# A change to a kernel

A Trainium2 kernel in Tile. Each change is traced through the code before it is run; then its result is given, and at the end why.

## The inputs

From the reference program:

~~~python
D_MODEL = 1024
BATCH = 1
SEQ = 1024
DEPTH = 1
CTX_LEN = 256
GRID_W = 64
CHUNK = 64
EPS = 1e-6
GLA_HEADS = 4
GLA_DK = 64
GLA_DV = 128
GLA_INNER = GLA_HEADS * GLA_DV
GLA_RANK = 16
GLA_GATE_NORM = 16.0
SSD_HEADS = 8
SSD_P = 64
SSD_N = 64
SSD_GROUPS = 2
SSD_INNER = SSD_HEADS * SSD_P
SSD_CONV_DIM = SSD_INNER + 2 * SSD_GROUPS * SSD_N
CONV_K = 3
D_MIX = GLA_INNER + SSD_INNER
D_FF = -(-8 * D_MODEL // (3 * 256)) * 256
PROJ_SIZES = (GLA_HEADS * GLA_DK, GLA_HEADS * GLA_DK, GLA_INNER, GLA_INNER, 2 * GLA_RANK,
              SSD_INNER, SSD_CONV_DIM, 2 * SSD_HEADS)
D_IN_PROJ = sum(PROJ_SIZES)
PROJ_SPLITS = tuple(int(s) for s in np.cumsum(PROJ_SIZES)[:-1])
DEPTH_2 = 2
N_META = 16
POOL_WIDTH = D_MODEL // 2
POOL_WINDOWS = (2, 4, 8, 16)
POOL_GROUPS = len(POOL_WINDOWS)
POOL_GROUP_DIM = POOL_WIDTH // POOL_GROUPS
N_HEADS = 8
QK_NOPE_DIM = 64
QK_ROPE_DIM = 32
QK_HEAD_DIM = QK_NOPE_DIM + QK_ROPE_DIM
V_HEAD_DIM = 64
MLA_WIDTH = N_HEADS * V_HEAD_DIM
def setup_inputs(seed=0):
    out = dict(first_inputs(seed))
    for name, value in second_inputs(seed + 1).items():
        if name != "x":
            out[name + "_2"] = value
    return out
def setup_inputs(seed=0):
    import zlib
    import numpy as np
    out = dict(_drawn_inputs(seed))
    spreads = {}
    factors = {'ctx': 2.94,
     'c_ctx': 4.583,
     'conv_b': 5.998,
     'gla_bg_f': 3.611,
     'gla_bg_b': 3.731,
     'meta_tokens_2': 6.7,
     'norm_gain_2': 8.0,
     'pool_scale_2': 8.0,
     'q_a_norm_gain_2': 8.0,
     'kv_a_norm_gain_2': 8.0,
     'w_q_b_2': 3.538,
     'q_norm_gain_2': 8.0,
     'k_norm_gain_2': 8.0}
    for name, (base, spread) in spreads.items():
        noise = np.random.default_rng([zlib.crc32(name.encode()), seed]).standard_normal(out[name].shape)
        drawn = base * np.exp(spread * noise) if base else spread * noise
        out[name] = __import__('jax').numpy.asarray(drawn.astype(out[name].dtype))
    for name, factor in factors.items():
        out[name] = (out[name] * factor).astype(out[name].dtype)
    return out
~~~

## The kernel

This version passes the check below. Parts that the changes do not touch are left out, as marked.

~~~python
from contextlib import ExitStack, contextmanager
from itertools import chain, cycle, islice
import numpy as np
import concourse.bass as bass
import concourse.tile as tile
from concourse import mybir
F32 = mybir.dt.float32
F32R = mybir.dt.float32r
I32 = mybir.dt.int32
BF16 = mybir.dt.bfloat16
U8 = mybir.dt.uint8
AF = mybir.ActivationFunctionType
ALU = mybir.AluOpType
AX = mybir.AxisListType
PSUM = bass.MemoryType.PSUM
DRAM = bass.MemoryType.DRAM
D = 1024
T = 1024
TC = 256
TA = T + TC
NT = T // 128
# ... lines 22 to 26 left out
L2 = T + NM
# ... lines 28 to 30 left out
WINS = tuple((NM + 128 * i, 128) for i in range(NT))
B_U, B_ZP, B_CQ, B_CKV, B_KR, B_ZM, B_GP, B_GM = 0, 512, 1024, 1792, 2048, 2080, 2592, 3616
# ... lines 33 to 35 left out
def _constants():
    j = np.arange(128)[:, None]
    i = np.arange(128)[None, :]
    lv = []
    for b in (32, 16, 8, 4, 2):
        h = b // 2
        lv.append(((j // b) == (i // b)) & ((j % b < h) != (i % b < h)))
    lv.append(j == i)
    lv = [m[:, :64] | m[:, 64:] for m in lv]
# ... lines 45 to 57 left out
    for dr in range(2):
        eq, km = [], []
        for b in GLA_B:
            hb = b // 2
            first = lambda a: a % b < hb
            same = t // b == u // b
            own = same & (first(t) == first(u))
            half = lambda m, s: m[:, ~first(u[0]) if s else first(u[0])]
            eq.append(half(own & ((t >= u) if dr else (t <= u)), 1 - dr))
            km.append(half(own & ((t < u) if dr else (t > u)), dr))
        gm.append(np.concatenate(eq[:4] + km[:4] + eq[4:] + km[4:6] + ([t >= u, t < u] if dr else [t <= u, t > u]), axis=1))
    return {
        "k_gm": np.stack(gm, axis=1).astype(np.float32),
        "k_ident": np.eye(128, dtype=np.float32),
        "k_lvl": np.stack(lv, axis=1).astype(np.float32),
# ... lines 73 to 77 left out
class Builder:
# ... lines 79 to 84 left out
    def sbt(self, shape, dtype=F32, tag=None, bufs=1, name=None, pool=None):
        return (pool or self.sb)(tag or name).tile(list(shape), dtype, tag=tag or name, name=name or tag, bufs=bufs)
# ... lines 87 to 110 left out
        self.sb, self.wp, self.ps, self.pbufs, self.wbufs, self.turn = old
# ... lines 112 to 122 left out
    def pst(self, shape, tag="mm"):
        if tag in self.turn:
            tag = next(self.turn[tag])
        return self.ps[tag].tile(list(shape), F32, tag=tag, name=tag, bufs=self.pbufs[tag])
# ... lines 127 to 130 left out
    def hi(self, out, src, eng="act"):
        nc = self.nc
        if eng == "act":
            nc.scalar.copy(out, src)
# ... lines 135 to 160 left out
    def mm3(self, out, terms, start=True, stop=True):
        nc = self.nc
        n = len(terms)
        for j, (ah, al, bh, bl) in enumerate(terms):
            nc.tensor.matmul(out, ah, bh, start=start and j == 0, stop=False)
            nc.tensor.matmul(out, ah, bl, start=False, stop=False)
            ins = nc.tensor.matmul(out, al, bh, start=False, stop=stop and j == n - 1)
        return ins
# ... lines 169 to 206 left out
    def setup(self):
# ... lines 208 to 211 left out
        rows = lambda a: a.rearrange("(r c) -> r c", c=128)
        self.load(cc[0:8], rows(d["c"][0]))
        self.load(cc[8:16], rows(d["c_ctx"]))
# ... lines 215 to 217 left out
        ps = self.pst([128, 512], tag="ax")
# ... lines 219 to 221 left out
        nc.scalar.mul(self.ct[:, :, 0:2], ps[:, 0:16].rearrange("p (s k) -> p k s", s=2), 0.5)
    def vectors(self):
        nc, d = self.nc, self.d
        rows = lambda a: a.rearrange("(r c) -> r c", c=128)
        v1 = self.sbt([128, 128], name="v1")
        nc.vector.memset(v1, 0.0)
        self.load(v1[0:48], rows(d["b_mod"][0]))
        self.load(v1[48:56], rows(d["norm_mix_pre"][0]))
        self.load(v1[56:62], rows(d["conv_b"][0]))
        self.load(v1[62:64], rows(d["gla_bg_f"][0]))
        self.load(v1[64:66], rows(d["gla_bg_b"][0]))
        self.load(v1[66:120], d["conv_w"][0].rearrange("a b (r c) -> (a b r) c", c=128))
        self.load(v1[120:121], rows(d["gla_norm"][0]))
# ... lines 235 to 239 left out
        ps = self.pst([128, 512], tag="ax")
# ... lines 241 to 249 left out
        vh = self.const([128, 152], 0)
        nc.vector.tensor_scalar(vh, self.vc[:, 0:152], 0.5, None, ALU.mult)
        self.g_glah = vh[:, 120:121]
        self.v2h = vh[:, 128:152]
    def mod01(self):
# ... lines 255 to 257 left out
        bc = lambda a: a.unsqueeze(2).to_broadcast([128, a.shape[1], 2])
        for h in range(2):
# ... lines 260 to 275 left out
            hs = slice(4 * h, 4 * h + 4)
            for g, o in enumerate((self.mS, self.mA)):
                nc.vector.tensor_tensor(o[:, hs], pt[:, :, 32 * g:32 * g + 2], bc(self.bm[:, 8 * g + 4 * h:8 * g + 4 * h + 4]), ALU.add)
            nc.vector.scalar_tensor_tensor(self.mA[:, hs], self.mA[:, hs], 1.0, bc(self.g_pre[:, hs]), ALU.add, ALU.mult)
    def norm_rows(self, src, t0, nt):
# ... lines 281 to 290 left out
        for t, x in enumerate(xs):
# ... lines 292 to 307 left out
    def proj_alloc(self):
        dram = lambda shape, name: self.dr.tile(shape, F32, name=name)
        self.kd = dram([2, 128, TA], "kd")
        self.qd = dram([2, 128, T], "qd")
        self.vd1 = dram([TA // 128, 128, 512], "vd1")
        self.xbc = dram([6, 128, TA], "xbc")
        self.srd = dram([NT, 128, 512], "srd")
        self.szd = dram([4, 128, T], "szd")
        self.gtd = dram([2, TA // 128, 128, 512], "gtd")
        self.og = dram([NT, 128, 512], "ogla")
        self.x1d = dram([NT, 128, D], "x1d")
        self.fad = dram([D_FF // 128, 128, T], "fad")
        self.so = dram([NT, 128, 512], "so")
        self.yd = dram([NT, 128, D], "yd")
# ... lines 322 to 328 left out
    def proj_slices(self, w, hc, hl, evac):
        if hc:
            self.gemm_fm(w, 8, hc, ((0, TC),), lambda ps, c0, n: evac(ps, T, n))
# ... lines 332 to 335 left out
    def proj_lrdt(self, hc, hl):
# ... lines 337 to 345 left out
        for _ in self.proj_slices(self.wsplit(wf, 8, 128), hc, hl, lambda ps, c0, n: nc.scalar.copy(lrdt[:, c0:c0 + n], ps)):
# ... lines 347 to 349 left out
    def proj_copy(self, col, dst, hc, hl, scale=1.0):
        nc = self.nc
        def evac(ps, c0, n):
            o = self.sbt([128, 512], tag="pe", bufs=2, pool=self.pe)
            nc.scalar.mul(o[:, :n], ps, scale)
            self.store(dst[:, c0:c0 + n], o[:, :n])
        yield from self.proj_fm_steps(col, hc, hl, evac)
    def proj_conv(self, i, hc, hl):
        nc = self.nc
        dims = {0: (T // 64, 64), T: (1, TC)}
# ... lines 360 to 364 left out
        def evac(ps, c0, n):
            o = T if c0 >= T else 0
            gw = dims[o][1]
            r0 = (c0 - o) // gw
            nc.scalar.copy(grid[o][:, 1 + r0:1 + r0 + n // gw, 1:1 + gw], ps.rearrange("p (r w) -> p r w", w=gw))
        self.proj_fm(C_X + 128 * i, hc, hl, evac)
        for o, g in grid.items():
# ... lines 372 to 374 left out
            for j, (a, c) in enumerate(taps):
# ... lines 376 to 385 left out
    def proj_tm(self, col, hc, hl, evac):
        for c in range(2):
            w = [self.wload(self.d["w_in"][0, kk * 512:(kk + 1) * 512, col + c * 256:col + (c + 1) * 256], 4, 256) for kk in range(2)]
            for h, t0, nt in ((hl, 0, NT),) + (((hc, NT, TC // 128),) if hc else ()):
# ... lines 390 to 396 left out
    def proj_v(self, hc, hl):
        def evac(ps, t, c):
            o = self.sbt([128, 512], tag="pe", bufs=2, pool=self.pe)
            self.nc.scalar.copy(o[:, :256], ps)
# ... lines 401 to 421 left out
    def front(self, hl):
        d = self.d
        with self.phase("fr", psum=turns(mm="mm pa mm pa", ax="pb pb pc", gt="pd")) as self.fr:
            hc = tuple(self.sbt([128, 8, TC], F32R, name="hc" + x) for x in "hl")
            with self.phase("s1", psum=None):
                self.to_fm_mod(d["ctx"][0], 0, 2, 1, *hc)
                for t0 in range(0, NT, 4):
# ... lines 429 to 444 left out
    def gate_setup(self):
# ... lines 446 to 449 left out
        for i, x in enumerate("fb"):
# ... lines 451 to 455 left out
        nc.gpsimd.memset(self.reset[:, T:T + 1], 0.0)
# ... lines 457 to 461 left out
        for dr, x in enumerate("fb"):
# ... lines 463 to 465 left out
        nc.scalar.activation(self.nea, self.nea, AF.Exp)
        nc.vector.tensor_scalar(self.nea, self.nea, -1.0, None, ALU.mult)
    @staticmethod
    def chunks(a):
        return a[:, 0:T].rearrange("p (c t) -> p c t", t=128)
    def reverse_cum(self, u, c, g):
        nc = self.nc
        nc.vector.tensor_tensor(u, g, c, ALU.subtract)
        uv, tot = self.chunks(u), self.chunks(c)[:, :, 127:128]
        nc.vector.tensor_tensor(uv, uv, tot.to_broadcast(list(uv.shape)), ALU.add)
        nc.vector.tensor_scalar(u[:, T:TA], u[:, T:TA], c[:, TA - 1:TA], None, ALU.add)
    def chunk_rest(self, out, c, dr):
        nc = self.nc
        ov, cv = self.chunks(out), self.chunks(c)
        tot = cv[:, :, 0:1] if dr else cv[:, :, 127:128]
        nc.vector.tensor_tensor(ov, tot.to_broadcast(list(cv.shape)), cv, ALU.subtract)
        tot = c[:, T:T + 1] if dr else c[:, TA - 1:TA]
        nc.vector.tensor_scalar(out[:, T:TA], c[:, T:TA], -1.0, tot, ALU.mult, ALU.add)
    def gla_gates(self, tiles, lrdt):
        nc = self.nc
        xs, es = [], []
        for t0 in tiles:
            x, e = (self.sbt([128, TA], tag=t, bufs=2)[:, 0:1024] for t in ("gx", "ge"))
            for j in range(2):
                ps = self.pst([128, 512], tag="gt")
                nc.tensor.matmul(ps, lrdt[:, (t0 + j) * 128:(t0 + j + 1) * 128], self.wg, start=True, stop=True)
                nc.scalar.copy(x[:, 512 * j:512 * j + 512], ps)
            nc.scalar.activation(e, x, AF.Abs)
            nc.scalar.activation(e, e, AF.Exp, scale=-1.0)
            xs.append(x)
            es.append(e)
            if len(xs) == 2 or t0 == tiles[-1]:
                for z in es:
                    nc.scalar.activation(z, z, AF.Ln, bias=1.0)
                for x, e, t in zip(xs, es, tiles[tiles.index(t0) + 1 - len(xs):]):
                    nc.vector.scalar_tensor_tensor(e, x, 0.0, e, ALU.min, ALU.subtract)
                    h, l = x.bitcast(F32R), e.bitcast(F32R)
                    self.hi(h, e)
                    self.lo(l, e, h)
                    for i, z in enumerate((x, e)):
                        self.store(self.gtd[i, t:t + 2].rearrange("t p c -> p t c"), z.rearrange("p (t c) -> p t c", t=2))
                xs, es = [], []
    def gla_sums(self, out, g, t, dr, c0, n, more=None):
        nc = self.nc
        terms = [(x[:, t, dr], self.gm[:, dr, c0:c0 + n]) for x in g]
        if more is not None:
            terms += [(x[:, more, dr], self.gone) for x in g]
        for i, (a, m) in enumerate(terms):
            nc.tensor.matmul(out, a, m, start=i == 0, stop=i == len(terms) - 1)
    def gla_pair(self, p):
# ... lines 516 to 522 stand in the diff
            nc.scalar.copy(g[i][:, 0, 0, 0:1], self.ones[:, 0:1])
            self.load(g[i].bitcast(F32), self.gtd[i, :, :, p * 256:(p + 1) * 256].rearrange("t p (d c) -> p t d c", d=2))
        self.load(k, self.kd[p])
        self.load(q, self.qd[p])
        self.load(v, self.vd1[:, :, p * 256:(p + 1) * 256].rearrange("t p c -> p t c"))
        kdT = self.sbt([128, TA // 128, 2, 2, 64], tag="kdT")
        qd = [self.sbt([128, T], tag=f"qd{h}") for h in range(2)]
        dec = self.sbt([128, 2, NT], tag="gdec", bufs=2)
        for dr in range(2):
            e2 = self.sbt([128, TA], tag="gE2", bufs=2, pool=self.pg)
            for t0 in range(0, TA // 128, 4):
                m = min(4, TA // 128 - t0)
                ps = self.pst([128, 512], tag="pr")
                for j in range(m):
                    t = t0 + j
                    more = {(0, NT): NT + 1, (1, NT + 1): NT}.get((dr, t))
                    self.gla_sums(ps[:, j * 128:(j + 1) * 128], g, t, dr, GLA_E, 128, more)
                nc.scalar.activation(e2[:, t0 * 128:(t0 + m) * 128], ps[:, :m * 128], AF.Exp, scale=G)
            nc.gpsimd.tensor_tensor(e2, k, e2, ALU.mult)
            for t0 in range(0, TA // 128, 4):
                m = min(4, TA // 128 - t0)
                ps = self.pst([128, 512], tag="pr")
                for j in range(m):
                    nc.tensor.transpose(ps[:, j * 128:(j + 1) * 128], e2[:, (t0 + j) * 128:(t0 + j + 1) * 128], self.ident)
                nc.scalar.copy(kdT[:, t0:t0 + m, :, dr, :], ps[:, :m * 128].rearrange("p (t h k) -> p t h k", h=2, k=64))
        S = self.sbt([128, NT, 2, 128], tag="gS")
        f, bk = slice(0, 64), slice(64, 128)
        lhs = lambda t, h: kdT[:, t, h].rearrange("p d k -> p (d k)")
        vh = lambda t, h: v[:, t, h * 128:(h + 1) * 128]
        ps = self.pst([128, 512], tag="pr")
        for h in range(2):
            for t in range(2):
                nc.tensor.matmul(ps[:, h * 128:(h + 1) * 128], lhs(NT + t, h), vh(NT + t, h), start=t == 0, stop=t == 1)
        pv = ps[:, 0:256].rearrange("p (h v) -> p h v", h=2)
        nc.scalar.copy(S[f, 0], pv[f])
        nc.scalar.copy(S[bk, NT - 1], pv[bk])
        for t0 in range(0, NT, 2):
            ps = self.pst([128, 512], tag="pr")
            for j in range(4):
                ins = nc.tensor.matmul(ps[:, j * 128:(j + 1) * 128], lhs(t0 + j // 2, j % 2), vh(t0 + j // 2, j % 2), start=True, stop=True)
            pv = ps.rearrange("p (t h v) -> p t h v", t=2, h=2)
            n = min(2, NT - 1 - t0)
            nc.scalar.copy(S[f, t0 + 1:t0 + 1 + n], pv[f, 0:n])
# ... lines 566 to 572 stand in the diff
            cs = slice(HC * half, HC * half + HC)
            hs = slice(HC * half * 128, HC * (half + 1) * 128)
            E = []
            for c0, n in GLA_P:
                E.append(self.sbt([128, HC, 2, 512], tag="gE", bufs=2, pool=self.pg))
                for j in range(HC):
                    ps = self.pst([128, 2, 512], tag="lv")
                    for dr in range(2):
                        self.gla_sums(ps[:, dr, 0:n], g, HC * half + j, dr, c0, n)
                    nc.scalar.activation(E[-1][:, j, :, 0:n], ps[:, :, 0:n], AF.Exp, scale=G)
            ch = lambda a: a.rearrange("p (c t) -> p c t", t=128)
            for dr in range(2):
                e1 = E[1][:, :, dr, 320:448]
                for h in range(2):
# ... lines 587 to 635 stand in the diff
            ss = self.sbt([128, 4, 2], tag="gss", bufs=2)
            ps = self.pst([128, 4, 2, 128], tag="lv")
# ... lines 638 to 644 stand in the diff
                for h in range(2):
                    nc.scalar.activation(jk, ps[:, j, h], AF.Square, accum_out=ss[:, j, h:h + 1])
            rr = self.rsq(ss.rearrange("p c h -> p (c h)"), 8, 1.0 / 128, EPS)
            nc.vector.tensor_tensor(y, ps, rr.rearrange("p (c h) -> p c h", h=2).unsqueeze(3).to_broadcast([128, 4, 2, 128]), ALU.mult)
            self.store(self.og[cs, :, p * 256:(p + 1) * 256].rearrange("c p v -> p c v"), y.rearrange("p c h v -> p c (h v)"))
            yield ins
    def gla(self):
        nc = self.nc
        self.lvl = self.sbt([128, 6, 64], U8, name="lvl")
        lv = self.sbt([128, TA], tag="gE2", bufs=2, pool=self.pg)
        self.load(lv[:, :384], self.d["k_lvl"].rearrange("p l i -> p (l i)"))
        nc.vector.tensor_copy(self.lvl, lv[:, :384].rearrange("p (l i) -> p l i", l=6))
        self.gm = self.sbt([128, 2, GLA_E + 128], F32R, name="gm")
        gm = self.sbt([128, NT // 2, 2, 512], tag="gE", bufs=2, pool=self.pg).rearrange("p c d t -> p (c d t)")[:, 0:2 * GLA_E + 256]
        gm = gm.rearrange("p (d c) -> p d c", d=2)
        self.load(gm, self.d["k_gm"])
# ... lines 661 to 671 stand in the diff
        xT = self.sbt([128, TA // 128, 512], name="xT")
        S = self.sbt([128, NT, 8, 64], name="sS")
        with self.phase("sa", psum=turns(ax="pa", md="pc", bt="pd", ic="pb")):
            drive(self.ssd_states(xT, S), chain(islice(fill, 8), self.mod25()), 4.0)
        with self.phase("so", split=True, psum=turns(qk="pc", cf="pd", e="pa", py="pb", pt="pb")):
            drive(self.ssd_out(xT, S), fill, 0.3)
    def ssd_setup(self):
        nc, d = self.nc, self.d
        tri = self.sbt([128, 2, 128], name="trif")
        self.load(tri, d["k_tri"])
        self.tri = self.const([128, 2, 128], 0)
        nc.vector.tensor_copy(self.tri, tri)
        self.trir = self.sbt([128, 2, 128], F32R, name="trir", pool=self.p1)
        nc.vector.tensor_copy(self.trir, tri)
        self.identr = self.sbt([128, 128], F32R, name="identr", pool=self.p1)
        nc.vector.tensor_copy(self.identr, self.ident)
        self.dsk = self.const([128, 4], 1)
        for e in range(2):
            self.load(self.dsk[64 * e:64 * e + 64], d["d_skip"][0].rearrange("(t e) -> e t", e=2)[e].partition_broadcast(64))
        nc.vector.tensor_scalar(self.dsk, self.dsk, 4.0, None, ALU.mult)
        self.gssd = self.const([128, 512], 1)
        self.load(self.gssd, d["ssd_norm"][0].partition_broadcast(128))
        self.cl = self.sbt([128, T], F32R, name="cl", pool=self.p1)
        self.sel = self.const([128, 19], 1)
        self.load(self.sel, d["k_sel"])
        nc.vector.tensor_copy(self.cl, self.sel[:, 16:17].to_broadcast([128, T]))
        self.ecols = self.const([128, TA // 128, 2, 16], 1)
        self.dec = self.const([128, 8, NT], 1)
    def ssd_gates(self, lrdt):
        nc = self.nc
        R = slice(64, 104)
        x = lrdt[R]
        e, u, l = (self.sbt([128, TA], tag=t, bufs=2)[R] for t in ("gx", "ge", "gx"))
        nc.vector.tensor_scalar(x, x, self.dtb[R], None, ALU.add)
        nc.scalar.activation(e, x, AF.Abs)
        nc.scalar.activation(e, e, AF.Exp, scale=-1.0)
        nc.vector.tensor_scalar(u, e, 1.0, None, ALU.add)
        nc.scalar.activation(l, u, AF.Ln)
        nc.vector.tensor_scalar(u, u, -1.0, None, ALU.add)
        nc.vector.tensor_tensor(e, e, u, ALU.subtract)
        nc.vector.tensor_tensor(l, l, e, ALU.add)
        dt = x
        nc.vector.scalar_tensor_tensor(dt, x, 0.0, l, ALU.max, ALU.add)
        a = e
        nc.vector.tensor_scalar(a, dt, self.nea[R], None, ALU.mult)
        c = u
        nc.vector.tensor_tensor_scan(c, self.reset[R], a, 0.0, ALU.mult, ALU.add)
        self.reverse_cum(l[32:40], c[32:40], a[32:40])
        nc.vector.tensor_copy(c[32:40], l[32:40])
        e1 = a
        nc.scalar.activation(e1[:, 0:T], c[:, 0:T], AF.Exp)
# ... lines 723 to 728 left out
        dec = self.sbt([128, NT], name="sdec")[R]
        nc.vector.tensor_copy(dec[0:32], self.chunks(e1)[0:32, :, 127])
        nc.vector.tensor_copy(dec[32:40], self.chunks(e1)[32:40, :, 0])
        self.cd = self.dr.tile([2, 2, 2, 8, T], F32, name="cd")
        self.decd = self.dr.tile([2, 8, NT], F32, name="decd")
        ch = self.sbt([128, T], F32R, tag="sch", bufs=2)[R]
        cl = self.cl[R]
        nc.vector.tensor_copy(ch, c[:, 0:T])
        nc.vector.tensor_tensor(cl, c[:, 0:T], ch.bitcast(F32), ALU.subtract)
        nc.vector.tensor_copy(self.cl[0:40], ch)
        eh = self.sbt([128, T], F32R, tag="sch", bufs=2)[R]
        el = e1[:, 0:T].bitcast(F32R)
        nc.vector.tensor_copy(eh, e1[:, 0:T])
        nc.vector.tensor_tensor(el, e1[:, 0:T], eh.bitcast(F32), ALU.subtract)
        for dr in range(2):
            r = slice(32 * dr, 32 * dr + 8)
            for i, z in enumerate((ch, cl)):
                self.store(self.cd[dr, i, 0], z[r].bitcast(F32))
            for i, z in enumerate((eh, el)):
                self.store(self.cd[dr, i, 1], z[r].bitcast(F32))
            self.store(self.decd[dr], dec[r])
            self.load(self.dec[64 * dr:64 * dr + 64], self.decd[dr].partition_broadcast(64))
        for t in range(TA // 128):
            ps = self.pst([128, 512], tag="gt")
            ts = slice(t * 128, (t + 1) * 128)
            for j, z in enumerate((dt, e2)):
# ... lines 755 to 758 left out
    def ssd_weighted(self, xT, t, j):
        xw = self.sbt([128, 2, 8, 64], tag="xw", bufs=2)
        xv = xT[:, t].rearrange("p (h c) -> p h c", h=8)
        for dr in range(2):
            w = self.ecols[:, t, j, dr * 8:dr * 8 + 8].unsqueeze(2).to_broadcast([128, 8, 64])
            self.nc.gpsimd.tensor_tensor(xw[:, dr], xv, w, ALU.mult)
        return xw
    def ssd_states(self, xT, S):
        nc = self.nc
        NA = TA // 128
        f, bk = slice(0, 64), slice(64, 128)
        for i in range(4):
            xf = self.sbt([128, TA], tag="xf")
            self.load(xf, self.xbc[i])
            for t0 in range(0, NA, 4):
# ... lines 774 to 777 left out
                nc.scalar.copy(xT[:, t0:t0 + m, i * 128:(i + 1) * 128], ps[:, :m * 128].rearrange("p (t c) -> p t c", t=m))
        yield
        def increments(tt):
            out = []
            B = []
            for t in tt:
# ... lines 784 to 789 left out
                nc.scalar.copy(Bd[:, :, 0], pv)
                nc.scalar.copy(Bd[:, :, 1], pv)
                B.append((Bd, self.ssd_weighted(xT, t, 1)))
            for g in range(2):
                ps = self.pst([128, 512], tag="ic")
                for i, (Bd, xw) in enumerate(B):
# ... lines 796 to 799 left out
        for g, pv in enumerate(increments((NT, NT + 1))):
            hs = slice(4 * g, 4 * g + 4)
            nc.scalar.copy(S[f, 0, hs], pv[f, 0])
            nc.scalar.copy(S[bk, NT - 1, hs], pv[bk, 1])
        for t in range(NT):
            for g, pv in enumerate(increments((t,))):
                hs = slice(4 * g, 4 * g + 4)
                if t < NT - 1:
                    nc.scalar.copy(S[f, t + 1, hs], pv[f, 0])
                if t > 0:
                    nc.scalar.copy(S[bk, t - 1, hs], pv[bk, 1])
            if t % 2:
                yield
        for c in range(NT - 1):
            b = NT - 1 - c
            for e, r, i, o in ((nc.vector, f, c, c + 1), (nc.gpsimd, bk, b, b - 1)):
                s = self.sbt([128, 8, 64], tag=f"sst{o < i:d}")
                e.tensor_tensor(s[r], S[r, i], self.dec[r, :, i:i + 1].to_broadcast([64, 8, 64]), ALU.mult)
                e.tensor_tensor(S[r, o], S[r, o], s[r], ALU.add)
        yield
    def ssd_out(self, xT, S):
        nc = self.nc
        crow = [self.sbt([128, 8, 128], F32R, name=f"crow{dr}") for dr in range(2)]
        for dr in range(2):
            nc.vector.tensor_copy(crow[dr], self.sel[:, 8 * dr:8 * dr + 8].unsqueeze(2).to_broadcast([128, 8, 128]))
        esel = self.sbt([128, 2, 128], F32R, name="esel")
        for dr in range(2):
            for e in range(2):
                c = 17 if e == dr else 18
                nc.vector.tensor_copy(esel[:, dr, 64 * e:64 * e + 64], self.sel[:, c:c + 1].to_broadcast([128, 64]))
# ... lines 830 to 832 left out
        for c in range(NT):
# ... lines 834 to 846 left out
            nc.scalar.copy(cb, pc)
            E = {}
            for dr in range(2):
                for g in range(2):
                    ps = self.pst([128, 4, 128], tag="e")
                    nc.tensor.matmul(ps, self.identr, self.trir[:, dr:dr + 1].to_broadcast([128, 4, 128]), start=True, stop=False)
# ... lines 853 to 855 left out
                    nc.vector.tensor_tensor(e, e, cb[:, g:g + 1].to_broadcast([128, 4, 128]), ALU.mult)
# ... lines 857 to 859 left out
            for g in range(2):
# ... lines 861 to 863 left out
                nc.vector.tensor_tensor(CF[:, 4 * g:4 * g + 4], ps, Cd[:, g].unsqueeze(1).to_broadcast([128, 4, 128]), ALU.mult)
            py = self.pst([128, 4, 128], tag="py")
            for hp in range(4):
                for j in range(3):
                    for e in range(2):
                        h = 2 * hp + e
                        a, m = (S[:, c, h], CF[:, h]) if j == 2 else (xd[:, j, h], E[j, h // 4][:, h % 4])
# ... lines 871 to 875 left out
            nc.gpsimd.tensor_tensor(xc, xc, self.dsk.unsqueeze(2).to_broadcast([128, 4, 128]), ALU.mult)
# ... lines 877 to 892 left out
    def mod25(self):
        nc, d = self.nc, self.d
        post = {2: "norm_mix_post", 4: "norm_ffn_pre", 5: "norm_ffn_post"}
        for i0 in (2, 4):
# ... lines 897 to 899 left out
            for j in range(4):
                i, cs = i0 + j // 2, slice(j % 2 * 512, j % 2 * 512 + 512)
# ... lines 902 to 904 left out
            if i0 == 4:
                nc.gpsimd.tensor_scalar(row[0:64], row[0:64], 1.0, 1.0, ALU.mult, ALU.add)
            ps = self.pst([128, 512], tag="md")
            for k in range(8):
                wm = self.sbt([128, 2 * D], tag="wm", bufs=2)
                self.load(wm, d["w_mod"][0, k * 128:(k + 1) * 128, i0 * D:(i0 + 2) * D])
# ... lines 911 to 915 left out
            for j in range(4):
                self.store(self.mrowd[i0 - 2 + j // 2:i0 - 1 + j // 2, j % 2 * 512:j % 2 * 512 + 512], row[32 * j:32 * j + 1])
# ... lines 918 to 921 left out
    def rms_rows(self, parts, key, p=128):
# ... lines 923 to 926 left out
        for i, a in enumerate(parts):
# ... lines 928 to 931 left out
    def to_fm(self, x, p, col, hh, hl):
        nc = self.nc
        for k0 in range(0, 8, 4):
# ... lines 935 to 938 left out
            nc.scalar.copy(oh, ps[:, :, :p])
            nc.vector.tensor_tensor(ol, ps[:, :, :p], oh.bitcast(F32), ALU.subtract)
    def residual(self, x, parts, gate, t):
# ... lines 942 to 944 left out
        for i, a in enumerate(parts):
# ... lines 946 to 958 left out
    def mix_fm(self, x, scale, tag, pool=None):
        nc = self.nc
        ps = self.pst([128, 4, 128], tag=tag)
# ... lines 962 to 964 left out
        if scale is None:
            nc.scalar.copy(oh, ps)
            nc.vector.tensor_tensor(ol, ps, oh.bitcast(F32), ALU.subtract)
        else:
            nc.scalar.mul(oh, ps, scale)
            nc.vector.scalar_tensor_tensor(ol, ps, scale, oh.bitcast(F32), ALU.mult, ALU.subtract)
        return oh, ol
    def mix_ssd(self):
        nc = self.nc
        for c in range(2):
            cs = slice(c * 512, (c + 1) * 512)
            w = self.mix_w(512, c * 512, 512, "ws", self.pm)
            for t in range(NT):
                os = self.sbt([128, 512], tag="os", pool=self.pm)
                self.load(os, self.so[t])
                oh, ol = self.mix_fm(os, None, "mm", self.pm)
                ps = self.pst([128, 512], tag="mm")
                self.mm3(ps, [(oh[:, k], ol[:, k], *w[k]) for k in range(4)])
                y = self.sbt([128, 512], tag="ys", bufs=2, pool=self.pm)
                nc.scalar.copy(y, ps)
                self.store(self.yd[t, :, cs], y)
                yield
    def mix_out(self, h2):
# ... lines 988 to 992 left out
        for t in range(NT):
# ... lines 994 to 1060 left out
        add = lambda o, a, b, op: nc.gpsimd.tensor_tensor(o, a, b, op)
# ... lines 1062 to 1072 left out
    def halves(self, w, x, n):
# ... lines 1074 to 1084 left out
        ps = product(a11, b11)
        p1 = self.sbt([128, 512], tag="hp", bufs=2)[:, :n]
        nc.scalar.copy(p1, ps)
        u1 = add("hu", product(s2, t2), p1)
        ps = product(a12, b21)
        nc.vector.tensor_tensor(p1, ps, p1, ALU.add)
        u2 = add("hv", product(s3, t3), u1)
        ps = product(s1, t1)
        nc.vector.tensor_tensor(u1, ps, u1, ALU.add)
        c22 = add("hw", ps, u2)
        ps = product(s4, b22)
        nc.vector.tensor_tensor(u1, ps, u1, ALU.add)
        ps = product(a22, t4)
# ... lines 1098 to 1122 left out
    def ffn_down(self, work, done):
# ... lines 1124 to 1127 left out
        ya = self.sbt([128, NT, D], name="ya", pool=self.pr)
        f0 = 0
        for gi, g in enumerate(sizes):
# ... lines 1131 to 1140 left out
            for t in range(NT):
# ... lines 1142 to 1152 left out
                for c in range(2):
# ... lines 1154 to 1156 left out
                    if gi == 0:
                        nc.scalar.copy(ya[:, t, cs], ps)
# ... lines 1159 to 1166 left out
    def rope_tables(self):
# ... lines 1168 to 1177 left out
        nc.vector.tensor_tensor(ang, pf.unsqueeze(2).to_broadcast([128, 9, 16]), fr.unsqueeze(1).to_broadcast([128, 9, 16]), ALU.mult)
# ... lines 1179 to 1214 left out
    def b2_norm(self, y, p, col, h, grow, hn):
        r = self.rms_rows([y[:p]], "n", p)
        self.nc.gpsimd.tensor_tensor(hn[:p], y[:p], grow[:p], ALU.mult)
        self.nc.scalar.mul(hn[:p], hn[:p], r)
# ... lines 1219 to 1221 left out
    def b2_latent(self, l, col, nt, gains, h, slices, wins, also=()):
        nc = self.nc
        ch = self.sbt([128, nt, L2], F32R, name="lath")
        cl = self.sbt([128, nt, L2], F32R, name="latl")
        sq = self.sbt([128, L2], name="csq")
        def evac(ps, c0, n, i):
            cs = slice(c0, c0 + n)
            g = gains[:, i:i + 1]
            nc.scalar.mul(ch[:, i, cs], ps, g)
            nc.vector.scalar_tensor_tensor(cl[:, i, cs], ps, g, ch[:, i, cs].bitcast(F32), ALU.mult, ALU.subtract)
# ... lines 1232 to 1247 left out
        ps = self.pst([128, 512], tag="po")
        for j, (w0, _, _) in enumerate(wins):
# ... lines 1250 to 1256 left out
        return ch, cl, inv
    def b2_rope_gain(self, l, name):
# ... lines 1259 to 1262 left out
        g1, g2 = (g[:, 16 * i:16 * i + 16].unsqueeze(1).to_broadcast([128, 9, 16]) for i in range(2))
# ... lines 1264 to 1271 left out
    def rope(self, x, nh, t):
# ... lines 1273 to 1275 left out
        bc = lambda z, k: z.unsqueeze(1).to_broadcast([128, nh] + k)
# ... lines 1277 to 1280 left out
    def heads_out(self, x, n, col, dst, w0, m):
        nc = self.nc
        o = self.sbt([96, n, 128], tag="hT", bufs=2)
        for h0 in range(0, n, 4):
# ... lines 1285 to 1287 left out
            nc.scalar.mul(o[:, h0:h0 + 4], ps[0:96], col)
        self.store(dst[:, :, w0:w0 + m], o[:, :, 0:m])
    def b2_kv(self, l, h, wins):
        nc, d = self.nc, self.d
        kr = self.sbt([32, L2], name="kr")
        ch, cl, inv = self.b2_latent(l, B_CKV, 2, self.v2c[:, 12 + 2 * l:14 + 2 * l], h, S2, wins,
                                     (B_KR, lambda ps, c0, n: nc.scalar.copy(kr[:, c0:c0 + n], ps[0:32])))
# ... lines 1295 to 1297 left out
        for j, (w0, m, jt) in enumerate(wins):
# ... lines 1299 to 1301 left out
            for c in range(2):
                ps = self.pst([128, 512], tag="s")
                ins = self.mm3(ps, [(ch[:, k, ws], cl[:, k, ws], w[c][0][:, k], w[c][1][:, k]) for k in range(2)])
# ... lines 1305 to 1310 left out
            nc.scalar.copy(kt, pk[:, 0:32].rearrange("p (a b) -> p a b", a=2))
# ... lines 1312 to 1320 left out
            self.rope(kt.unsqueeze(1), 1, t[:, jt])
            x = self.sbt([128, 8, 96], tag="qkx", bufs=2)
            v = self.sbt([128, 8, 64], tag="vt", bufs=2)
            for c, pv in enumerate(pvs):
                hs = slice(4 * c, 4 * c + 4)
                nc.vector.tensor_tensor(x[:, hs, 0:64], pv[:, :, 0:64], fk[:, hs].unsqueeze(2).to_broadcast([128, 4, 64]), ALU.mult)
                nc.scalar.mul(v[:, hs], pv[:, :, 64:128], inv[:, 0, j:j + 1])
            nc.gpsimd.tensor_tensor(x[:, :, 64:96], kt.rearrange("p a b -> p (a b)").unsqueeze(1).to_broadcast([128, 8, 32]),
                                    rk.unsqueeze(2).to_broadcast([128, 8, 32]), ALU.mult)
            self.store(self.vd[w0:w0 + m], v[0:m].rearrange("p h c -> p (h c)"))
            self.heads_out(x, 8, col, self.kTd, w0, m)
            yield ins
    def b2_q(self, l, h, slices, wins):
        nc, d = self.nc, self.d
        ch, cl, inv = self.b2_latent(l, B_CQ, 6, self.v2c[:, 6 * l:6 * l + 6], h, slices, wins)
        t, col = self.b2_rope_gain(l, "q_norm_gain_2")
        nc.vector.tensor_scalar(col, col, float(96.0 ** -0.5), None, ALU.mult)
        for c in range(2):
# ... lines 1339 to 1343 left out
            for j, (w0, m, jt) in enumerate(wins):
                ws = slice(w0, w0 + 128)
                ps = self.pst([128, 512], tag="s")
                ins = self.mm3(ps[:, 0:384], [(ch[:, k, ws], cl[:, k, ws], *w[k]) for k in range(6)])
# ... lines 1348 to 1356 left out
                nc.vector.tensor_tensor(x, pv, rq.unsqueeze(2).to_broadcast([128, 4, 96]), ALU.mult)
                self.rope(x[:, :, 64:96].rearrange("p h (a b) -> p h a b", a=2), 4, t[:, jt])
                self.heads_out(x, 4, col, self.qTd[:, 4 * c:4 * c + 4], w0, m)
                yield ins
    def b2_meta_attention(self):
# ... lines 1362 to 1368 left out
        ps = self.pst([128, 512], tag="ax")
# ... lines 1370 to 1373 left out
        nc.vector.tensor_tensor(s, pv, self.tri[0:NM, 1:2, 0:NM].to_broadcast([NM, 8, NM]), ALU.add)
        mx = self.sbt([NM, 8, 1], tag="mmx", bufs=4)
        nc.vector.reduce_max(mx, s, axis=AX.X)
        nc.vector.tensor_tensor(s, s, mx.to_broadcast([NM, 8, NM]), ALU.subtract)
# ... lines 1378 to 1380 left out
        nc.vector.tensor_tensor(s, s, mx.to_broadcast([NM, 8, NM]), ALU.mult)
        ps = self.pst([128, 512], tag="ax")
# ... lines 1383 to 1386 left out
        ps = self.pst([128, 512], tag="ax")
# ... lines 1388 to 1403 left out
    def b2_scores(self, q, k, i):
# ... lines 1405 to 1411 left out
        for j in range(np_):
# ... lines 1413 to 1415 left out
            ins = self.mm3(ps[:, 0:c1 - c0], [(q[0][:, qs], q[1][:, qs], k[0][:, c0:c1], k[1][:, c0:c1])])
# ... lines 1417 to 1428 left out
        for j, (ps, c0, x) in enumerate(pcs):
# ... lines 1430 to 1434 left out
        return p, ins
    def b2_head(self, hd, og):
        nc = self.nc
        q = self.sbt([96, T], tag="aq")
# ... lines 1439 to 1444 left out
        qh, ql = (self.sbt([96, T], F32R, tag=n, bufs=2) for n in ("aqh", "aql"))
# ... lines 1446 to 1450 left out
        vh = self.vhl[hd % 2]
        for r, sl in ((slice(0, 128), slice(0, 8)), (slice(0, NM), slice(8, 9))):
            self.hi(vh[r, sl, 0:64], v[r, sl])
            self.lo(vh[r, sl, 64:128], v[r, sl], vh[r, sl, 0:64], 'pool')
        for m in range(4):
            P = []
            for a in range(2):
                p, ins = self.b2_scores((qh, ql), (kh, kl), 2 * m + a)
                P.append(p)
                yield ins
# ... lines 1461 to 1468 left out
            nc.tensor.matmul(po, vh[:, 8], pm[:, 0], start=True, stop=False)
            nc.tensor.matmul(po, vh[:, 8], pm[:, 1], start=False, stop=False)
            for g in range(m + 1):
# ... lines 1472 to 1488 left out
                for kk in range(2):
                    nc.tensor.matmul(po, vh[:, 2 * g + kk], th[:, kk], start=False, stop=False)
                    ins = nc.tensor.matmul(po, vh[:, 2 * g + kk], tl[:, kk], start=False, stop=last and kk == 1)
                if not last:
                    yield ins
            s = self.sbt([64, 256], tag="aos", bufs=2)
            nc.scalar.copy(s, po[64:128])
            e = hd % 2
            nc.vector.tensor_tensor(og[64 * e:64 * e + 64, 256 * m:256 * (m + 1)], po[0:64], s, ALU.add)
            yield ins
    def b2_pool(self, l, h, slices, yh, yl):
        nc, d = self.nc, self.d
        def means(g):
# ... lines 1502 to 1504 left out
            self.b2_fm(l, B_U + 128 * g, h, S2, lambda ps, c0, n: nc.scalar.copy(u[:, 16 + c0:16 + c0 + n], ps))
# ... lines 1506 to 1531 left out
        before = None
# ... lines 1533 to 1538 left out
    def b2_fillers(self, l, h, sl, pool):
# ... lines 1540 to 1552 left out
        for j, col in enumerate((B_GP, B_GM)):
            for i in range(8):
                yield from one(col + 128 * i, self.gd[j, i], False)
    def b2_merge(self, l, yp, om, mg, sl):
        nc, d = self.nc, self.d
        for m in range(8):
# ... lines 1559 to 1565 left out
            for c0, n in sl:
                cs = slice(c0, c0 + n)
                for j, x in enumerate((yp, om)):
# ... lines 1569 to 1571 left out
                nc.scalar.mul(mg[0][:, m, cs], g[0][:, cs], 0.5)
                nc.vector.scalar_tensor_tensor(mg[1][:, m, cs], g[0][:, cs], 0.5, mg[0][:, m, cs].bitcast(F32), ALU.mult, ALU.subtract)
    def layer(self, l, h, done):
# ... lines 1575 to 1578 left out
        wins = [(w0, m, j) for j, (w0, m) in enumerate(WINS)]
# ... lines 1580 to 1603 left out
        with self.phase(f"tl{l}", split=True, psum=turns(mm="mm s s mm s", gr="ax ax po")):
# ... lines 1605 to 1607 left out
            with self.phase(f"mg{l}", split=True, psum=None):
                for i in range(4):
# ... lines 1610 to 1612 left out
                    nc.scalar.mul(om[0][:, i, cs], o[:, cs], 0.5)
# ... lines 1614 to 1624 left out
            done = done()
            for w0, m, _ in wins if last else meta + wins:
                ws = slice(w0, w0 + 128)
                x = self.sbt([128, D], tag="xr", bufs=2)
                self.load(x[:m], d["meta_tokens_2"] if w0 == 0 else self.x2d[w0:w0 + m])
                for c in range(2):
                    ps = self.pst([128, 512], tag="mm")
                    cs = slice(c * 512, (c + 1) * 512)
                    self.mm3(ps, [(h[0][:, k, ws], h[1][:, k, ws], wo[k][0][:, cs], wo[k][1][:, cs]) for k in range(8)])
                    nc.vector.tensor_tensor(x[:m, cs], x[:m, cs], ps[:m], ALU.add)
                done(w0, m, x)
def turns(**kw):
    return {t: cycle(v.split()) for t, v in kw.items()}
def interleave(main, fill, n, tc=None, lag=2):
    due, inside, marks = 0.0, None, []
    for ins in main:
        due += n
        marks.append(ins)
        gate = marks[max(0, len(marks) - 1 - lag)]
        while due >= 1.0:
            with tc.issue_after(gate.ins) if tc and gate else ExitStack():
                inside = next(fill, None)
            due -= 1.0
    while inside:
        inside = next(fill, None)
def drive(main, fill, n, *gate):
    interleave(main, fill, n, *gate)
    for _ in fill:
        pass
def emit(nc, tc, d, dump=None, stop=None):
    b = Builder(nc, tc, d, dump)
    with ExitStack() as es:
        b.dr = es.enter_context(tc.tile_pool(name="dr", bufs=1, space=DRAM))
        es.enter_context(b.phase("root", psum=(("mm", 2),)))
        b.cst[0] = [b.sbt([128, 1104], name="cst0"), 0]
        with b.phase("b1", psum=None):
            b.cst[1] = [b.sbt([128, 1208], name="cst1"), 0]
            b.proj_alloc()
            with b.phase("pj", (2, 2), psum=(("pa", 2), ("pb", 2), ("pc", 1), ("pd", 1))) as b.p1:
                with b.phase("s0", psum=turns(mm="mm pa", ax="pb")):
                    b.setup()
                    b.mod01()
                with b.phase("hl", psum=None):
                    hl = tuple(b.sbt([128, 8, T], F32R, name="hl" + x) for x in "hl")
                    with b.phase("pe", psum=None) as b.pe:
                        b.front(hl)
                        with b.phase("sd", psum=None):
                            b.ssd(chain(b.proj_z(hl), b.proj_q(hl), b.proj_r(hl)))
            with b.phase("gl", psum=None, split=True) as b.pg:
# ... lines 1674 to 1680 stand in the diff
            es2.enter_context(b.phase("fw", (2, 4), psum=None))
            with b.phase("mx", split=True, psum=turns(mm="mm s s mm s", tp="ax", ax="po")):
                b.mix_out(h)
            b.dump("x1", b.x1d)
            if stop == "x1":
                return
            work = es2.enter_context(b.phase("fk", psum=None))
            with b.phase("ts", psum=turns(mm="mm s s mm s po ax ax"), side="right"):
                ts = [tuple(b.sbt([128, 4, 512], F32R, name=f"T{i}{x}") for x in "hl") for i in range(3)]
                with b.phase("fu", psum=None) as b.sg:
                    b.sb = work
                    b.ffn_plain(h, (0, 1))
                    x = b.halves_x(h, ts)
                    next(x)
                    b.ffn_plain(h, (2,))
                    for _ in x:
                        pass
                    b.ffn_halves(h, ts, range(3, D_FF // 128))
            es2.enter_context(b.phase("ff", psum=turns(mm="mm s s mm s po", tp="ax")))
            b.pr = es2.enter_context(b.phase("fr", psum=None, side="right"))
            grow = b.b2_gain(0, b.pr)
            def ffn_done(t, y, tmp):
                b.store(b.x2d[NM + t * 128:NM + (t + 1) * 128], y)
                if t == 0:
                    xm = b.sbt([128, D], tag="xr", bufs=2, pool=b.pr)
                    b.load(xm[0:NM], d["meta_tokens_2"])
                    b.b2_norm(xm, NM, 0, h, grow, xm)
                b.b2_norm(y, 128, NM + t * 128, h, grow, tmp)
            b.ffn_down(work, ffn_done)
        b.dump("x2", b.x2d[NM:L2])
        b.dump("b2h0h", h[0].bitcast(F32))
        b.dump("b2h0l", h[1].bitcast(F32))
        if stop == "x2":
            return
        def done0():
            grow = b.b2_gain(1)
            def done(w0, m, x):
                if w0:
                    b.store(b.x2d[w0:w0 + m], x[:m])
                b.b2_norm(x, m, w0, h, grow, b.sbt([128, D], tag="rt", bufs=2))
            return done
        def done1():
            return lambda w0, m, x: b.store(d["out"][0, w0 - NM:w0 - NM + m], x[:m])
        with b.phase("b2", (2, 3), psum=None):
            b.layer(0, h, done0)
            b.dump("hres0", b.x2d[NM:L2])
            b.dump("b2h1h", h[0].bitcast(F32))
            b.dump("b2h1l", h[1].bitcast(F32))
            if stop == "l0":
                return
            b.layer(1, h, done1)
_OUT = (1, T, D)
def kernel(**inputs):
# ... lines 1734 to 1737 left out
    d = {
        n: nc.dram_tensor(f"in_{n}", list(a.shape), mybir.dt.from_np(a.dtype), kind="ExternalInput").ap()
        for n, a in arrays.items()
    }
    d["out"] = nc.dram_tensor("out_0_dram", list(_OUT), F32, kind="ExternalOutput").ap()
# ... lines 1743 to 1746 left out
~~~

## The check

Each version is built for the chip and then run in the instruction-level simulator with its race detector on. The run must end, and the outputs must be finite and agree with the reference within bounds. A version can fail by a data race, a semaphore race, a deadlock, NaN or inf, wrong values, a read of memory that it has not written, or a refusal by the build. The simulator fills memory that was never written with NaN and refuses most reads of bytes that still belong to an earlier tile. Tile gives a tile its slot at its first write; tiles of one tag take their slots in the order in which the code first writes them, while other ready work may be reordered; a deadlock over slots is found when the kernel is built.

## Change 1, to the kernel above

~~~diff
--- before.py
+++ after.py
@@ -516,7 +516,7 @@
         nc = self.nc
         G = 1.0 / 16.0
         k = self.sbt([128, TA], tag="gk", bufs=2, pool=self.pg)
-        q = self.sbt([128, T], tag="gq", pool=self.pg)
+        q = self.sbt([128, T], tag="gq", bufs=2, pool=self.pg)
         v = self.sbt([128, TA // 128, 256], tag="gv", bufs=2)
         g = [self.sbt([128, TA // 128, 2, 128], F32R, tag=f"glog{i}", pool=self.pg) for i in range(2)]
         for i in range(2):
@@ -566,7 +566,7 @@
             n = min(t0, 1)
             nc.scalar.copy(S[bk, t0 - n:t0 + 1], pv[bk, 1 - n:2])
         yield ins
-        att = self.sbt([128, NT, 2, 128], tag="att")
+        att = self.sbt([128, 2, NT, 128], tag="att")
         rows = [slice(64 * h, 64 * h + 64) for h in range(2)]
         HC = NT // 2
         for half in range(2):
@@ -587,49 +587,45 @@
                     r, o = rows[h], rows[dr]
                     nc.vector.tensor_tensor(ch(qd[h][o, hs]), ch(q[r, hs]), e1[r], ALU.mult)
                     nc.vector.tensor_copy(dec[o, h, cs], e1[r, :, 0 if dr else 127])
-            attd = self.sbt([128, HC, 2, 64], tag="attd", bufs=2)
+            attd = self.sbt([128, 2, HC, 64], tag="attd", bufs=2)
+            borders = list(range(NT - 1)) if half else []
             for li, b in enumerate(GLA_B + (1,)):
-                qb = self.qblk[self.qi % 2]
-                self.qi += 1
+                qb = self.sbt([128, HC * 128], tag="gqm", bufs=2)
                 km = k[:, hs]
                 if b == 1:
-                    for h, r in enumerate(rows):
-                        nc.scalar.mul(qb[r, :, h], ch(q[r, hs]), 2.0)
+                    nc.scalar.mul(qb, q[:, hs], 2.0)
                 else:
                     hb = b // 2
                     nat = lambda a: a.rearrange("p (c n s t) -> p c n s t", c=HC, s=2, t=hb)
                     ev = lambda dr, o: E[li // 4][:, :, dr, o:o + 64].rearrange("p c (n t) -> p c n t", t=hb)
                     for s in range(2):
-                        eq = ev(1 - s, 64 * (li % 4))
-                        for h, r in enumerate(rows):
-                            o = qb[r, :, h].rearrange("p c (n s t) -> p c n s t", s=2, t=hb)[:, :, :, s]
-                            nc.vector.tensor_tensor(o, nat(q[r, hs])[:, :, :, s], eq[r], ALU.mult)
+                        nc.vector.tensor_tensor(nat(qb)[:, :, :, s], nat(q[:, hs])[:, :, :, s], ev(1 - s, 64 * (li % 4)), ALU.mult)
                     if b > 2:
-                        km = self.sbt([128, HC * 128], tag="gkm", bufs=3)
+                        km = self.sbt([128, HC * 128], tag="gkm", bufs=2)
                         for s in range(2):
                             nc.vector.tensor_tensor(nat(km)[:, :, :, s], nat(k[:, hs])[:, :, :, s], ev(s, 64 * (li % 4) + (192 if li > 3 else 256)), ALU.mult)
-                ps = self.pst([128, HC, 2, 64], tag="lv")
+                ps = self.pst([128, 2, 512], tag="lv")[:, :, 0:HC * 64].rearrange("p h (c t) -> p h c t", t=64)
                 for c in range(HC):
                     for e in range(2):
-                        j0, i0 = c * 128 + 64 * e, 64 * (1 - e if b == 128 else e)
-                        ins = nc.tensor.matmul(ps[64 * e:64 * e + 64, c], km[:, j0:j0 + 64], qb[:, c, :, i0:i0 + 64], start=True, stop=True)
+                        j0, i0 = c * 128 + 64 * e, c * 128 + 64 * (1 - e if b == 128 else e)
+                        for h, r in enumerate(rows):
+                            ins = nc.tensor.matmul(ps[64 * e:64 * e + 64, h, c], km[r, j0:j0 + 64], qb[r, i0:i0 + 64], start=True, stop=True)
                 if b == 128:
                     for e in range(2):
-                        nc.scalar.copy(att[64 * e:64 * e + 64, cs, :, 64 - 64 * e:128 - 64 * e], ps[64 * e:64 * e + 64])
+                        nc.scalar.copy(att[64 * e:64 * e + 64, :, cs, 64 - 64 * e:128 - 64 * e], ps[64 * e:64 * e + 64])
                 elif b == 64:
                     nc.scalar.copy(attd, ps)
                 else:
-                    nc.vector.copy_predicated(attd.rearrange("p c h t -> p (c h) t"), self.lvl[:, li - 2:li - 1].to_broadcast([128, 2 * HC, 64]),
-                                              ps.rearrange("p c h t -> p (c h) t"))
+                    nc.vector.copy_predicated(attd, self.lvl[:, li - 2:li - 1].unsqueeze(1).to_broadcast([128, 2, HC, 64]), ps)
+                for c in borders[li:li + 1]:
+                    o = NT - 1 - c
+                    for h in range(2):
+                        nc.vector.scalar_tensor_tensor(S[f, c + 1, h], S[f, c, h], dec[f, h, c:c + 1], S[f, c + 1, h], ALU.mult, ALU.add)
+                        nc.vector.scalar_tensor_tensor(S[bk, o - 1, h], S[bk, o, h], dec[bk, h, o:o + 1], S[bk, o - 1, h], ALU.mult, ALU.add)
                 if b == 1:
                     for e in range(2):
-                        nc.scalar.copy(att[64 * e:64 * e + 64, cs, :, 64 * e:64 * e + 64], attd[64 * e:64 * e + 64])
+                        nc.scalar.copy(att[64 * e:64 * e + 64, :, cs, 64 * e:64 * e + 64], attd[64 * e:64 * e + 64])
                 yield ins
-        for c in range(NT - 1):
-            b = NT - 1 - c
-            for h in range(2):
-                nc.vector.scalar_tensor_tensor(S[f, c + 1, h], S[f, c, h], dec[f, h, c:c + 1], S[f, c + 1, h], ALU.mult, ALU.add)
-                nc.vector.scalar_tensor_tensor(S[bk, b - 1, h], S[bk, b, h], dec[bk, h, b:b + 1], S[bk, b - 1, h], ALU.mult, ALU.add)
         for half in range(2):
             cs = slice(4 * half, 4 * half + 4)
             y = self.sbt([128, 4, 2, 128], tag="gy")
@@ -638,7 +634,7 @@
             for j in range(4):
                 c = 4 * half + j
                 for h in range(2):
-                    nc.tensor.matmul(ps[:, j, h], att[:, c, h], vh(c, h), start=True, stop=False)
+                    nc.tensor.matmul(ps[:, j, h], att[:, h, c], vh(c, h), start=True, stop=False)
                     ins = nc.tensor.matmul(ps[:, j, h], qd[h][:, c * 128:(c + 1) * 128], S[:, c, h], start=False, stop=True)
             jk = self.sbt([128, 128], BF16, tag="gjunk")
             for j in range(4):
@@ -661,11 +657,6 @@
         nc.scalar.copy(self.gm, gm)
         self.gone = self.sbt([128, 128], F32R, name="gone")
         nc.vector.tensor_copy(self.gone, self.ones[:, 0:1].to_broadcast([128, 128]))
-        self.qi = 0
-        self.qblk = [self.sbt([128, NT // 2, 2, 128], name=f"qblk{i}") for i in range(2)]
-        for t in self.qblk:
-            for h in range(2):
-                nc.gpsimd.memset(t[64 * h:64 * h + 64, :, 1 - h, :], 0.0)
         for p in range(2):
             yield from self.gla_pair(p)
     def ssd(self, fill):
@@ -1674,7 +1665,7 @@
                 for t in ("gE", "gk", "glog0", "glog1", "gq", "gE2"):
                     b.pg(t)
                 with b.phase("ms", psum=None) as b.pm, b.phase("gm", split=True, psum=(("lv", 2), ("pr", 2))):
-                    drive(b.gla(), b.mix_ssd(), 0.42)
+                    drive(b.gla(), b.mix_ssd(), 0.42, tc, 1)
         es.enter_context(b.phase("h", psum=(("s", 3), ("ax", 2), ("po", 1)), side="right"))
         h = tuple(b.sbt([128, 8, L2], F32R, name=f"H{x}") for x in "hl")
         with ExitStack() as es2:
~~~

### Trace

1. Hunks in order.
- `gq`: gains `bufs=2` in pool `pg`; one more slot of 1024 × 4 = 4096 B per partition.
- `att`: shape becomes [128, 2, NT, 128], same bytes.
- Level loop: `attd` becomes [128, 2, HC, 64]. `qb` is a new tag `gqm`, [128, 512] fp32, 2 slots. `gkm` goes from 3 slots to 2. The `lv` PSUM tile is [128, 2, 512], viewed as `p h c t`. One matmul per head, on 64 partitions. `copy_predicated` takes 4-D operands. The `S` recurrence moves into the loop through `borders`.
- The old recurrence loop is removed; the read becomes `att[:, h, c]`.
- `qblk`, `qi` and the GpSimd memsets are removed.
- `drive` gains `tc, 1`, so `issue_after` gates the `mix_ssd` filler.

2. SBUF growth per partition. Added: `gq` 4096 B and `gqm` 2 × 2048 = 4096 B. Removed: one `gkm` slot, 2048 B, and `qblk`, 2 × 4 × 2 × 128 × 4 = 8192 B. Net change is −2048 B. Pool `pg` alone grows by 4096 B, while the `gm` phase shrinks by 6144 B. The phase and pool setup lines are left out, so the total cannot be formed. `pg` encloses `gm`, so the peak while both are open falls.

3. PSUM space. Tag `lv` already holds `self.pst([128, 2, 512], tag="lv")` for the `E` sums, 4096 B, two banks. The new tile has that same size, so the slot does not grow.

4. Do two row tiles write one bank? `rows` = 0:64 and 64:128, so h=0 and h=1 are different row tiles of the array. The Trainium skill, "PSUM — Partial Sum Buffer", states that different row tiles may not access one bank at the same time, while different column tiles may. In the view, head h starts at fp32 column 512·h, byte 2048·h. Trip c=0, e=0: h=0 writes bytes 0–255 of the first bank, h=1 writes bytes 2048–2303, second bank. Trip c=3, e=1: h=0 writes bytes 768–1023, h=1 writes 2816–3071, on partitions 64:128. Each bank sees one row tile throughout this loop. The tile is 4096 B and padded to banks, so the halves are distinct banks.

5. Neighbours on TensorE. The previous user of a rotating `lv` slot is read by ScalarE or VectorE before release, and the new first write waits on that release. Filler matmuls from `mix_ssd` go to tag `mm`, another live tile. Every level matmul has `start=True, stop=True`; clearing written-bits leaves data intact and nothing accumulates, so the four `c` blocks in one bank survive.

6. Operand legality. `km[r, j0:j0 + 64]` and `qb[r, i0:i0 + 64]` both start at partition 64·h, so the row position agrees. The output starts at partition 64·e with 64 partitions, matching the 64 columns of `km`. Both operands are default F32. Output is [64, 64], within one bank.

7. Values of the products. Before, `qb[r, :, h]` held head h on its own rows and zeros on the other 64, so a 128-row contraction gave head h only. Now the contraction runs over rows r alone and gives the same sum. Index check: b=128, c=2, e=0 gives j0=256, i0=256+64=320, which was chunk 2, offset 64. For b=64, c=2, e=1: j0=320, i0=320. Last: c=3, e=1, i0=448, ending at 512, inside `qb`.

8. Is `qb` fully written before its read? For b=1, `nc.scalar.mul(qb, q[:, hs], 2.0)` covers all 512 columns on 128 partitions. Otherwise `nat(qb)[:, :, :, s]` for s=0 and s=1 covers both halves of every block. For b=128, hb=64, n=1: [128, 4, 1, 64] against `ev` of [128, 4, 1, 64]. For b=2, hb=1, n=64: shapes [128, 4, 64, 1] agree. The two head-wise products merge into one with unchanged factors. Both SBUF inputs start at partition 0. The memsets that were removed carried only the zero blocks, which have no reader now.

9. Slots of `gqm` and `gkm`. Level li takes slot li mod 2 of `gqm`; its write waits for the matmuls of level li−2, written earlier in the code and needing nothing from level li. `gkm` follows that pattern too. For b=2 and b=1, `km` is `k[:, hs]` and takes no slot. No cycle forms.

10. PSUM readers. `ps[64e:64e+64]` is [64, 2, 4, 64]; `att[64e:64e+64, :, cs, 64 columns]` is [64, 2, 4, 64], order h, c, t on both. Level 128 fills the off-diagonal 64-blocks and b=1 the diagonal ones, so each half covers its four chunks fully, and `att[:, h, c]` reads [128, 128] of written data. No read touches columns 256–511 of either bank, which stay unwritten. Each level's tile has one reading engine.

11. `copy_predicated`. The mask `self.lvl[:, li-2:li-1]` is [128, 1, 64], unsqueezed to [128, 1, 1, 64], broadcast to [128, 2, 4, 64]. Each operand has three free dims: mask steps 0, 0, 1; `ps` steps 512, 64, 1; `attd` is contiguous. Shapes agree and only one input lies in PSUM. Whether this instruction's layout takes three free dims on every operand, the Trainium skill does not say; this stays a risk of refusal that the printed lines do not settle.

12. Does the moved recurrence run all seven trips? `borders` has 7 entries when half=1. `GLA_B` is left out, but `lvl` has 6 masks indexed li−2, with b=128 and b=64 ahead of them, which gives li = 0..7. Trips li=0..6 give c=0..6; li=7 gives an empty slice. c=0: `S[f,1]` from `S[f,0]` with `dec[f,h,0]`, and `S[bk,6]` from `S[bk,7]` with `dec[bk,h,7]`. c=3: `S[f,4]`, `S[bk,3]`. c=6: `S[f,7]`, `S[bk,0]` with `dec[bk,h,1]`. The order equals the old loop.

13. Is `dec` ready? `dec[o, h, cs]` for chunks 4–7 is written at the head of half 1, before the level loop; chunks 0–3 in half 0. `S` was filled before the first `yield ins`. The loop rebinds `c` and `h`, which the next level resets, and `o`, which the changed level code no longer reads. `r` and `b` are untouched.

14. The gate. `n, *gate` = 0.42, `tc`, lag 1. Yields are matmul instructions: first `marks` has one entry and the gate is `marks[0]`; later `marks[len−2]`, always traced earlier. The edges run from filler TensorE instructions to earlier main matmuls. Main work uses `lv` and `pr`; the filler uses `mm`, `os`, `ys` and `ws` in `pm`. No printed main instruction waits on a filler tile, so the edge cannot close a cycle. `mix_ssd` yields None, so the trailing `while inside` is skipped and `drive` drains the rest.

15. Weighing. No certain fault appears. The riskiest new access is the pair of row-tile matmuls into one `lv` tile, closed by the view `[128, 2, 512]...rearrange("p h (c t) -> p h c t", t=64)`, which puts each head in its own bank. Remaining possibilities, ranked: refusal of the 4-D `copy_predicated` or of pool space, then a conflict report on the shared tile. The version is expected to pass.

Verdict before the run: it passes the check (chance of passing: 72 in 100).

### Result

The version passed the check. It also gave the right result on a Trainium2 chip.

## Why change 1 passed

A near version failed with a data race:

~~~text
PsumBankConflict: PSUM bank conflict (core 0): PE WRITE(lv_4799) and the earlier PE WRITE(lv_4799) both use PSUM bank 2, partitions 0-31, and nothing orders them: the earlier instruction is PE instruction #2486 and engine PE is only synchronized with PE instructions through #2481. PSUM collision: two Tensor Engine matmuls from different row tiles (stationary operands at SBUF partitions 0 and 64, tiling mode 64x64) write the same PSUM bank quadrant (partitions 0-63 and 0-63) without ordering. The PE array runs different row tiles of one tiling mode concurrently; on trn2 this is NRT error 1004 (PSUM_COLLISION) at 4 or more fp32 columns per matmul and silently wrong sums at 1-2 columns.
[cut]
~~~

From that version to this one (the hunks that bear on the fault; 4 others are left out):

~~~diff
--- before.py
+++ after.py
@@ -605,18 +605,17 @@
                         for s in range(2):
                             nc.vector.tensor_tensor(nat(km)[:, :, :, s], nat(k[:, hs])[:, :, :, s], ev(s, 64 * (li % 4) + (192 if li > 3 else 256)), ALU.mult)
-                ps = self.pst([128, HC, 2, 64], tag="lv")
+                ps = self.pst([128, 2, 512], tag="lv")[:, :, 0:HC * 64].rearrange("p h (c t) -> p h c t", t=64)
                 for c in range(HC):
                     for e in range(2):
                         j0, i0 = c * 128 + 64 * e, c * 128 + 64 * (1 - e if b == 128 else e)
                         for h, r in enumerate(rows):
-                            ins = nc.tensor.matmul(ps[64 * e:64 * e + 64, c, h], km[r, j0:j0 + 64], qb[r, i0:i0 + 64], start=True, stop=True)
+                            ins = nc.tensor.matmul(ps[64 * e:64 * e + 64, h, c], km[r, j0:j0 + 64], qb[r, i0:i0 + 64], start=True, stop=True)
                 if b == 128:
                     for e in range(2):
-                        nc.scalar.copy(att[64 * e:64 * e + 64, cs, :, 64 - 64 * e:128 - 64 * e], ps[64 * e:64 * e + 64])
+                        nc.scalar.copy(att[64 * e:64 * e + 64, :, cs, 64 - 64 * e:128 - 64 * e], ps[64 * e:64 * e + 64])
                 elif b == 64:
                     nc.scalar.copy(attd, ps)
                 else:
-                    nc.vector.copy_predicated(attd.rearrange("p c h t -> p (c h) t"), self.lvl[:, li - 2:li - 1].to_broadcast([128, 2 * HC, 64]),
-                                              ps.rearrange("p c h t -> p (c h) t"))
+                    nc.vector.copy_predicated(attd, self.lvl[:, li - 2:li - 1].unsqueeze(1).to_broadcast([128, 2, HC, 64]), ps)
                 for c in borders[li:li + 1]:
                     o = NT - 1 - c
~~~

The change replaces one 128-row matmul per block with one matmul per head. `km[r, j0:j0 + 64]` starts at SBUF partition 0 for h=0 and 64 for h=1, so the heads run on different row tiles. The deciding rule stands in the message and in the Trainium skill, "PSUM — Partial Sum Buffer", which agree: different row tiles of one tiling mode must not write one PSUM bank quadrant at the same time.

The line that keeps it right is `self.pst([128, 2, 512], tag="lv")[:, :, 0:HC * 64].rearrange("p h (c t) -> p h c t", t=64)`. Head h starts at byte 2048·h and uses 4 × 64 × 4 = 1024 B, so each bank is written by one row tile.

The near version used `self.pst([128, HC, 2, 64], tag="lv")`, 4 × 2 × 64 × 4 = 2048 B, one bank, written through `ps[64 * e:64 * e + 64, c, h]`. At c=0, e=0, h=0 wrote bytes 0–255 and h=1 bytes 256–511, both on partitions 0–63. The message matches: stationary operands at partitions 0 and 64, outputs on 0-63 and 0-63, one bank of `lv_4799`. The exact trip is not named; e=0 follows from those partitions.

The original kernel had that one-bank tile too. There `km[:, j0:j0 + 64]` spanned all 128 rows, so no second row tile existed. The near version on a chip: not run.

The trace in hindsight. The forecast was right. Step 4 decided it: it named the row-tile rule and placed h=0 at bytes 0–1023 and h=1 at 2048–3071 of the two-bank tile.

The result settles the doubt of step 11: the four-dimensional `copy_predicated` was built and gave the right result on the chip. It also settles the space question of step 2 and the gate of step 14.

Step 2 rested on left-out phase and pool lines. Step 12 inferred eight levels from the six `lvl` masks, since `GLA_B` is left out. Step 14 rested on left-out lines for how a phase sets up its pools and for the bodies of `mix_w` and `mix_fm`; that tag `mm` belongs to the root phase is printed, in `b.phase("root", psum=(("mm", 2),))`.

To carry over. When a change splits a 128-row contraction into matmuls whose operands start at different partitions, such as 0 and 64, compute the byte offset of each output inside the PSUM tile and confirm that each row tile gets its own 2 KiB bank. Disjoint columns of one bank are not enough.
